# A change to a kernel

A Trainium2 kernel in raw Bass. Each change is traced through the code before it is run; then its result is given, and at the end why.

## The inputs

From the reference program:

~~~python
D_MODEL = 2048
BATCH = 1
SEQ = 256
DEPTH = 1
HEAD_DIM = 128
N_MEM = 256
GRID_W = 64
DIL_PAIRS = ((128, 1), (512, 4), (2048, 16))
A_HEADS_PER_GROUP = 2
A_HEADS = A_HEADS_PER_GROUP * len(DIL_PAIRS)
A_BLOCK = 64
B_Q_HEADS = 6
B_KV_HEADS = 2
B_QBLOCK = 128
ROPE_THETA = 10000.0
C_HEADS = 4
N_BRANCH = 3
REL_BUCKETS = 32
REL_MAX_DIST = 1024
D_FF = -(-8 * D_MODEL // (3 * 256)) * 256
EPS = 1e-6
NEG = -1e30
A_W = A_HEADS * HEAD_DIM
A_OUT_W = A_HEADS_PER_GROUP * HEAD_DIM
B_QW = B_Q_HEADS * HEAD_DIM
B_KVW = B_KV_HEADS * HEAD_DIM
C_W = C_HEADS * HEAD_DIM
IN_SPLITS = (A_W, A_W, A_W, B_QW, B_KVW, B_KVW, C_W, N_BRANCH * D_MODEL)
IN_W = sum(IN_SPLITS)
CHUNK = 64
Q_BLOCK = 2 * CHUNK
MIX_WIDTH = D_MODEL
ATTN_WIDTH = MIX_WIDTH // 2
ATTN_HEADS = 8
ATTN_HEAD_DIM = ATTN_WIDTH // ATTN_HEADS
LRU_WIDTH = MIX_WIDTH - ATTN_WIDTH
LRU_BLOCKS = 8
LRU_BLOCK_DIM = LRU_WIDTH // LRU_BLOCKS
CONV_WIDTH = 4
LRU_C = 8.0
OFF_Q = 0
OFF_K = OFF_Q + ATTN_WIDTH
N_ADA = 6
def setup_inputs(seed=0):
    out = dict(first_inputs(seed))
    for name, value in second_inputs(seed + 1).items():
        if name != "x":
            out[name + "_2"] = value
    return out
def setup_inputs(seed=0):
    import zlib
    import numpy as np
    out = dict(_drawn_inputs(seed))
    spreads = {}
    factors = {'g_mix': 3.485,
     'g_qa': 5.034,
     'g_ka': 5.51,
     'g_qb': 6.414,
     'g_kb': 6.907,
     'g_mem': 5.092,
     'g_qc': 6.806,
     'g_kc': 7.192,
     'conv_b_2': 19.491,
     'lru_b_a_2': 64.0,
     'lru_b_x_2': 64.0,
     'g_attn_out_2': 105.819,
     'g_lru_out_2': 111.903,
     'g_ffn': 5.381,
     'b_ada_2': 4.89,
     'g_mix_2': 3.933,
     'g_ffn_2': 17.398}
    for name, (base, spread) in spreads.items():
        noise = np.random.default_rng([zlib.crc32(name.encode()), seed]).standard_normal(out[name].shape)
        drawn = base * np.exp(spread * noise) if base else spread * noise
        out[name] = __import__('jax').numpy.asarray(drawn.astype(out[name].dtype))
    for name, factor in factors.items():
        out[name] = (out[name] * factor).astype(out[name].dtype)
    return out
~~~

## The kernel

This version passes the check below. Parts that the changes do not touch are left out, as marked.

~~~python
import math
import numpy as np
import concourse.bass as bass
from concourse import mybir
F32 = mybir.dt.float32
F32R = mybir.dt.float32r
U32 = mybir.dt.uint32
ALU = mybir.AluOpType
ACT = mybir.ActivationFunctionType
AX = mybir.AxisListType
P = 128
D = 2048
SEQ = 256
TOK = SEQ // P
KT = D // P
HD = 128
# ... lines 17 to 19 left out
A_HEADS, B_HEADS, B_KV, C_HEADS = 6, 6, 2, 4
ROPE_HEADS = B_HEADS + B_KV
HEADS = A_HEADS + B_HEADS + C_HEADS
# ... lines 23 to 32 left out
TOPK = 16
# ... lines 34 to 41 left out
Q_HEADS = Q_MEM + 2
Q_GATES = Q_HEADS + 8
Q_BRANCH = Q_GATES + 12
Q_WO = Q_BRANCH + 3
Q_FFN = Q_WO + 4
Q_IN2 = Q_FFN + 3 * FF_GROUPS
Q_OUT2 = Q_IN2 + 10
# ... lines 49 to 54 stand in the diff
TURN_AT = {2: 0, 4: 1, 6: 2, 8: 3, 10: 4, 13: 5, 15: 6, 17: 7}
OUTPUT_AT = {3: 0, 5: 1, 7: 2, 9: 3, 12: 4, 14: 5, 16: 6, 18: 7}
OUT_PIECES = [(0, 0), (0, 1), (1, 0), (1, 1), (0, 2), (0, 3), (1, 2), (1, 3)] + [(c, g) for c in (2, 3) for g in range(4)]
OUT_DONE = {5: 0, 7: 1, 11: 2, 15: 3}
C_GMEM, C_GMIX, C_GFFN, C_GMIX2, C_GFFN2 = (16 * i for i in range(5))
# ... lines 60 to 62 left out
C_BA = C_CONVB + 8
C_BX = C_BA + 8
# ... lines 65 to 69 left out
FOLD_MEM, FOLD_X, FOLD_O, FOLD_M, FOLD_FFN, FOLD_MIX2, FOLD_ATT, FOLD_LRU, FOLD_PEER = 0, 4, 8, 11, 15, 19, 23, 25, 27
SIGNALS = {
    "raw_in0": "DMA: piece in slot 0 is loaded (16 each)", "raw_in1": "slot 1", "raw_in2": "slot 2", "raw_in3": "slot 3",
# ... lines 73 to 79 left out
    "hank_in0": "DMA: bias of an even head", "hank_in1": "DMA: bias of an odd head",
    "warm": "ACT: the root's table is loaded", "sq_done": "ACT: sums of squares", "ms_done": "DVE: mean squares",
    "root_done": "ACT: their roots", "rstd_done": "DVE: one over the roots", "xn_done": "ACT: scaled copies",
    "fold_tr": "PE: groups turned", "fold_t": "DVE: groups with gain and shift", "fold_hi": "ACT: groups' leading parts",
    "fold_lo": "DVE: groups' rests", "dve_seq": "DVE: its own earlier instructions",
    "chunk_out": "ACT: chunks out of PSUM", "head_ms": "DVE: heads' mean squares", "head_root": "ACT: their roots",
    "head_n": "DVE: chunks normed", "head_tr": "PE: chunks turned", "head_T": "DVE: turned chunks out of PSUM",
    "att_s": "PE: heads' scores", "att_m": "DVE: maxima", "att_e": "ACT: exponentials (two a head)",
    "att_t": "PE: turned probabilities", "att_p": "DVE: these out of PSUM", "att_v": "PE: outputs",
    "att_o": "DVE: outputs out of PSUM", "cmb_d": "DVE: groups' maxima compared", "cmb_e": "ACT: their exponentials",
    "o_ready": "DVE: dilated groups joined", "gate_st": "DMA: gate chunks in DRAM",
    "gl_in0": "DMA: gate in ring slot 0", "gl_in1": "slot 1", "gl_in2": "slot 2", "gl_in3": "slot 3",
# ... lines 92 to 94 left out
    "bada_in": "DMA: bias of a split", "modrow": "DVE: halves of a split", "mod_st": "DMA: splits in DRAM",
    "modT_in": "DMA: shifts and scales by column", "ga1_in": "DMA: first gate",
# ... lines 97 to 100 left out
    "wf_in": "DMA: forget weights", "wfh": "ACT: their leading part", "wfl": "DVE: and rest", "f_mm": "PE: forget logits",
# ... lines 102 to 120 left out
    "hid_in1": "DMA: back, odd groups", "wc_in0": "DMA: weights of a group, slot 0", "wc_in1": "slot 1",
    "peer_product": "DVE: hidden values times weights", "peer_tr": "PE: turned", "peer_hi": "ACT: leading part",
# ... lines 123 to 125 left out
def program(nc, t):
# ... lines 127 to 133 left out
    XO = 96 * K
# ... lines 135 to 149 left out
    fold = at("fold", [P, 2, 4, SEQ], F32, A + 45 * K)
    probs = at("probs", [P, TOK, SEQ], F32, A + 45 * K)
    probsT = at("probsT", [P, TOK, SEQ], F32, A + 49 * K)
    gst = at("gst", [P, TOK, 512], F32, A + 53 * K)
    obuf = at("obuf", [P, TOK, HEADS, HD], F32, XO)
# ... lines 155 to 158 left out
    oTh = at("oTh", [P, 12, SEQ], F32R, A)
    oTl = at("oTl", [P, 12, SEQ], F32R, A + 12 * K)
    merged = at("merged", [P, TOK, D], F32, A + 24 * K)
    gl = at("gl", [P, 4, TOK, 512], F32, XO)
# ... lines 163 to 245 left out
    negm = small("negm", [P, TOK, HEADS])
    lsum = small("lsum", [P, TOK, HEADS])
    fac = small("fac", [P, TOK, HEADS])
    cmb = small("cmb", [P, 2, TOK, 6])
# ... lines 250 to 252 left out
    ps = nc.alloc_psum_tensor("ps", [P, 8, 512], F32)
    def pair(b):
        return ps[:, b:b + 2, :]
    def quarters(b):
        return ps[:, b:b + 2, :].rearrange("p b (k t) -> p (b k) t", t=SEQ)
    def fold_bank(f):
        if FOLD_ATT <= f < FOLD_LRU:
            return 6
        return 4 if FOLD_M <= f < FOLD_FFN else 4 + 2 * (f % 2)
    bias_d = nc.dram_tensor("bias_scratch", [6, 512], F32, kind="Internal").ap()
    gates_d = nc.dram_tensor("gates_scratch", [12, P, TOK * 512], F32, kind="Internal").ap()
# ... lines 264 to 268 left out
    def sem(name):
        if name not in sems:
            assert name in SIGNALS, name
            sems[name] = nc.alloc_semaphore(name)
        return sems[name]
    raw_in = [sem(f"raw_in{s}") for s in range(4)]
    hi_done, lo_done, piece_used = sem("hi_done"), sem("lo_done"), sem("piece_used")
    head_quads = [0, 2, 3, 4, 5, 6, 7]
    ADA_IN = [sem("ada_in0"), sem("ada_in1")]
    with nc.Block() as block:
        @block.sync
        def _(sp):
# ... lines 281 to 299 left out
            with sp.Fori(2, Q_BRANCH) as n:
                load(t["w_first"], n, n)
            with sp.Fori(0, Q_FFN - Q_BRANCH) as n:
                load(t["w_merge"], n + Q_BRANCH, n)
# ... lines 304 to 316 left out
        def _(pool):
            def rest_piece(q, s):
                pool.wait_ge(hi_done, 4 * q + (s + 1))
                if not isinstance(q, int) or q >= 1:
                    pool.wait_ge(piece_used, 4 * q + (s - 3))
                nc.gpsimd.tensor_tensor(lo[:, s, :], raw[:, s, :], hi[:, s, :].bitcast(F32), ALU.subtract)\
                    .then_inc(lo_done, 1)
# ... lines 324 to 332 left out
            def load_hankel(h):
                if h >= 2:
                    pool.wait_ge(sem("att_s"), h - 1)
                src = bass.AP(bias_d.tensor, h * 512, [[1, P], [1, 384]])
                pool.dma_start(hank[:, h % 2, :], src).then_inc(sem(f"hank_in{h % 2}"), 16)
            load_hankel(0)
            load_hankel(1)
# ... lines 340 to 349 stand in the diff
                rest_piece(Q_BRANCH + 1 + n // 4, n % 4)
            pool.wait_ge(sem("merge"), 4)
            pool.dma_start(x[:], t["x"].rearrange("(k p) d -> p k d", p=P)).then_inc(sem("x_back"), 16)
            pool.wait_ge(piece_used, 4 * Q_WO)
            def ada_piece(a, j, first):
                if not first:
# ... lines 356 to 375 left out
            for k, part in enumerate((0, 1, 3, 4)):
                with nc.allow_non_contiguous_dma(reason="a column of the modulation for each partition"):
                    pool.dma_start(modT[:, k, :], mod_d[part * D:(part + 1) * D].rearrange("(k p) -> p k", p=P))\
# ... lines 379 to 396 left out
            with pool.Fori(0, EARLY - 1) as g:
                for s in range(4):
                    rest_piece(g + (Q_PEER + 1), s)
# ... lines 400 to 429 left out
        def _(act):
# ... lines 431 to 435 left out
            def squares(u, c, src):
                if u and c == 2:
                    nc.scalar.activation(warm[:], ident[:, 0:1], ACT.Sqrt).then_inc(sem("warm"), 1)
                for k in range(TOK):
# ... lines 440 to 442 left out
                    nc.scalar.activation(gst[:, k], src[:, k, 512 * c:512 * c + 512], ACT.Square,
                                         accum_out=sq[:, k, c:c + 1]).then_inc(sem("sq_done"), 1)
            def norm(u, src, f0, dst_t, held=None, between=lambda g: None):
# ... lines 446 to 458 left out
                for g in range(4):
                    fold_hi(f0 + g, dst_t, 4 * g)
# ... lines 461 to 463 left out
            def fold_hi(f, dst, at0):
                act.wait_ge(sem("fold_t"), f + 1)
                nc.scalar.copy(dst[:, at0:at0 + 4, :], fold[:, f % 2]).then_inc(sem("fold_hi"), 1)
            act.wait_ge(sem("ident_in"), 16)
            nc.scalar.activation(warm[:], ident[:, 0:1], ACT.Sqrt).then_inc(sem("warm"), 1)
            for g in range(2):
                round_piece(0, g)
                fold_hi(FOLD_MEM + g, memTh, 4 * g)
# ... lines 472 to 475 left out
            for g in (2, 3):
                fold_hi(FOLD_MEM + g, memTh, 4 * g)
# ... lines 478 to 488 left out
            def memory_out(dst, b):
# ... lines 490 to 492 left out
                ins.then_inc(sem("chunk_out"), 1)
            def between_scales_and_folds():
                round_piece(1, 3)
                act.wait_ge(piece_used, 4)
                memory_out(lambda k: gst[:, k, :], 0)
                round_piece(2, 0)
# ... lines 499 to 508 stand in the diff
                    if n == 1:
                        act.wait_ge(sem("fold_lo"), FOLD_O)
                    if n >= 2:
                        act.wait_ge(sem("head_tr"), n)
                    if n >= 1:
                        nc.scalar.copy(stage[:], pair(2 * (q % 2))).then_inc(sem("chunk_out"), 1)
                    act.wait_ge(sem("head_ms"), n + 1)
                    nc.scalar.activation(hss[:, 1, :], hss[:, 0, :], ACT.Sqrt).then_inc(sem("head_root"), 1)
                elif q == 1:
                    act.wait_ge(sem("bias_st"), 16)
                    memory_out(lambda k: vC[:, k].rearrange("p h d -> p (h d)"), 2)
                else:
# ... lines 521 to 526 stand in the diff
                if s == 3:
                    c = q - Q_GATES
                    if c >= 1:
                        act.wait_ge(sem("gate_st"), 16 * c)
# ... lines 531 to 558 stand in the diff
                if n + 3 < 12:
                    if n >= 1:
                        act.wait_ge(sem("gated"), n)
                    load_gate(n + 3)
                if n % 3 == 1 and n >= 4:
                    fold_hi(FOLD_M + n // 3 - 1, hTh, 4 * (n // 3 - 1))
            nc.scalar.activation(cs[:], cs[:], ACT.Silu).then_inc(sem("cs_done"), 1)
            def ffn_fold_hi(g):
                act.wait_ge(piece_used, 4 * Q_WO + 13 + g)
                fold_hi(FOLD_FFN + g, hTh, 4 * g)
            for n in range(16):
                q, s = divmod(4 * Q_WO + n, 4)
                round_piece(q + 1, s)
                if n == 0:
                    fold_hi(FOLD_M + 3, hTh, 12)
# ... lines 574 to 583 left out
            def silu(g):
                first = isinstance(g, int) and g == 0
                act.wait_ge(piece_used, 4 * Q_FFN + 4 if first else 12 * g + 4 * Q_FFN)
                if first:
# ... lines 588 to 595 left out
            for j in range(8):
                q, s = divmod(4 * Q_FFN + j, 4)
# ... lines 598 to 600 left out
            def ffn_hi(b, to):
                act.wait_ge(sem("ffn_tr"), b + 1)
                nc.scalar.copy(to[:], quarters(4)).then_inc(sem("ffn_hi"), 1)
# ... lines 604 to 623 left out
            def exp2(h):
# ... lines 625 to 627 left out
                for k in range(TOK):
                    keys = P * (k + 1)
                    nc.scalar.activation(probs2[:, h % 2, k, 0:keys], ps[:, 6, SEQ * k:SEQ * k + keys], ACT.Exp,
                                         bias=negm[:, k, h:h + 1], accum_out=lsum[:, k, h:h + 1])\
                        .then_inc(sem("exp2"), 1)
            def attention_squares():
                act.wait_ge(sem("output2"), H2)
                for k in range(TOK):
                    nc.scalar.activation(probs2[:].rearrange("p a b n -> p (a b n)"),
                                         att2[:, k].rearrange("p h d -> p (h d)"), ACT.Square,
                                         accum_out=ssum[:, k:k + 1]).then_inc(sem("ssq2"), 1)
# ... lines 639 to 646 left out
            def lru_gates(n):
                act.wait_ge(sem("lru_mm"), n + 1)
                nc.scalar.activation(uT[:, n, :], ps[:, 6 + n % 2, 0:SEQ], ACT.Sigmoid,
                                     bias=cols[:, C_BA + n:C_BA + n + 1]).then_inc(sem("r_out"), 1)
                if n >= 2:
                    act.wait_ge(sem("i_used"), n - 1)
                nc.scalar.activation(istage[:, n % 2, :], ps[:, 6 + n % 2, SEQ:2 * SEQ], ACT.Sigmoid,
                                     bias=cols[:, C_BX + n:C_BX + n + 1]).then_inc(sem("i_out"), 1)
            def decays(half):
# ... lines 656 to 659 left out
                for n in tiles:
                    nc.scalar.activation(dec[:, n, :], uT[:, n, :], ACT.Exp, scale=spn[:, 0, n:n + 1])\
# ... lines 662 to 665 left out
            def lru_gelu(n):
                act.wait_ge(sem("in_tr"), 7 + n)
                nc.scalar.activation(gyT[:, 4 * n:4 * n + 4, :], quarters(4), ACT.Gelu_apprx_tanh)\
                    .then_inc(sem("gy_T"), 1)
            for c in range(IN_CHUNKS):
                q = Q_IN2 + c
                for s in range(4):
# ... lines 673 to 680 left out
                    if (c, s) == (1, 3):
                        act.wait_ge(sem("lg_abs"), 1)
                        nc.scalar.activation(lgate[:, 1, :], lgate[:, 1, :], ACT.Exp, scale=-1.0)\
                            .then_inc(sem("lg_exp"), 1)
                    if (c, s) == (4, 1):
                        act.wait_ge(sem("lam_n"), 1)
                        nc.scalar.activation(lam[:, 1, :], lam[:, 0, :], ACT.Exp).then_inc(sem("lam_e"), 1)
# ... lines 688 to 699 left out
                    if (c, s) == (9, 1):
                        fold_hi(FOLD_ATT, attTh, 0)
                    if (c, s) == (9, 2):
                        fold_hi(FOLD_ATT + 1, attTh, 4)
                        lru_gelu(0)
                act.wait_ge(piece_used, 4 * q + 4)
                if c in TURNED:
# ... lines 707 to 709 left out
                    if c == 9:
                        act.wait_ge(sem("fold_lo"), FOLD_LRU)
                    if c == 0:
                        act.wait_ge(sem("fold_lo"), FOLD_ATT)
# ... lines 714 to 718 left out
            for n in range(16):
                q, s = divmod(4 * Q_OUT2 + n, 4)
# ... lines 721 to 724 left out
                if n == 2:
                    act.wait_ge(sem("lru_ms"), 1)
                    nc.scalar.activation(lrs[:, 0, :], lrs[:, 0, :], ACT.Sqrt).then_inc(sem("lru_root"), 1)
                    fold_hi(FOLD_LRU, hTh, 8)
                    fold_hi(FOLD_LRU + 1, hTh, 12)
# ... lines 730 to 736 left out
            for c in range(4):
# ... lines 738 to 743 left out
                else:
                    act.wait_ge(sem("fold_lo"), FOLD_PEER + 4)
# ... lines 746 to 764 left out
            def choice_exp(s):
                if s == 0:
                    act.wait_ge(sem("wexp_in"), 1)
                    nc.scalar.activation(picks[:, :, 2], picks[:, :, 2], ACT.Exp).then_inc(sem("wexp"), 1)
# ... lines 769 to 785 left out
            def peer_hi(b, u):
                act.wait_ge(sem("peer_tr"), b + 1)
                nc.scalar.copy(pactTh[:, u], quarters(4)).then_inc(sem("peer_hi"), 1)
# ... lines 789 to 820 left out
        def _(dve):
# ... lines 822 to 827 left out
            def rest_piece(q, s):
                dve.wait_ge(hi_done, 4 * q + (s + 1))
                if not isinstance(q, int) or q >= 1:
                    dve.wait_ge(piece_used, 4 * q + (s - 3))
                V.tensor_tensor(lo[:, s, :], raw[:, s, :], hi[:, s, :].bitcast(F32), ALU.subtract).then_inc(lo_done, 1)
            def rest_quad(q):
                for s in range(4):
                    rest_piece(q, s)
            def fold_lo(f, dst, at0):
                dve.wait_ge(sem("fold_hi"), f + 1)
                V.tensor_tensor(dst[0][:, at0:at0 + 4, :], fold[:, f % 2], dst[1][:, at0:at0 + 4, :].bitcast(F32),
                                ALU.subtract).then_inc(sem("fold_lo"), 1)
            def fold_ready(f, turned):
                if turned is not None:
                    dve.wait_ge(sem("fold_tr"), turned)
                if f >= 2:
                    dve.wait_ge(sem("fold_hi"), f - 1)
                    dve.wait_ge(sem("fold_lo"), f - 1)
# ... lines 846 to 856 left out
            def folds(u, f0, scale_at, shift, scale_tile=None, between=lambda g: None):
                src = cols if scale_tile is None else scale_tile
                th, tl = (memTh, memTl) if u == 0 else (hTh, hTl)
                for g in range(4):
                    f = f0 + g
                    turned = f + 1 if f < FOLD_LRU else f - 1
                    fold_ready(f, turned)
                    for k in range(4):
                        kt = 4 * g + k
                        col = src[:, scale_at + kt:scale_at + kt + 1]
                        if shift is None:
                            ins = V.tensor_scalar(fold[:, f % 2, k], quarters(fold_bank(f))[:, k], col, None, ALU.mult)
                        else:
                            ins = V.tensor_scalar(fold[:, f % 2, k], quarters(fold_bank(f))[:, k], col,
                                                  modT[:, shift, kt:kt + 1], ALU.mult, ALU.add)
                    ins.then_inc(sem("fold_t"), 1)
                    if g >= 1:
                        fold_lo(f - 1, (tl, th), 4 * g - 4)
                        between(g - 1)
                fold_lo(f0 + 3, (tl, th), 12)
# ... lines 877 to 879 left out
            for g in range(4):
                f = FOLD_MEM + g
                fold_ready(f, f + 1)
                for k in range(4):
                    ins = V.tensor_scalar(fold[:, f % 2, k], quarters(fold_bank(f))[:, k],
                                          cols[:, C_GMEM + 4 * g + k:C_GMEM + 4 * g + k + 1], None, ALU.mult)
                ins.then_inc(sem("fold_t"), 1)
                if g < 2:
                    rest_piece(0, g)
                    fold_lo(f, (memTl, memTh), 4 * g)
                if g == 1:
                    rest_piece(0, 2)
            fold_lo(FOLD_MEM + 2, (memTl, memTh), 8)
            rest_piece(0, 3)
            fold_lo(FOLD_MEM + 3, (memTl, memTh), 12)
            mean_squares(0)
            rest_piece(1, 0)
            one_over_root(0)
            rest_piece(1, 1)
# ... lines 899 to 902 left out
            rest_piece(1, 2)
            rest_piece(1, 3)
            rest_piece(2, 0)
            folds(1, FOLD_X, C_GMIX, None, between=lambda g: rest_piece(2, 1) if g == 0 else None)
            rest_piece(2, 2)
            def head_norm(q):
                n = head_quads.index(q)
                dve.wait_ge(sem("chunk_out"), q + 1)
                if q == 0:
                    dve.wait_ge(sem("fold_lo"), FOLD_O)
                h8 = (gst if q == 0 else stage)[:].rearrange("p k (h d) -> p (k h) d", d=HD)
                s8 = stage2[:].rearrange("p k (h d) -> p (k h) d", d=HD)
                step(V.tensor_tensor(s8, h8, h8, ALU.mult))
                step(V.tensor_reduce(hss[:, 0, :], s8, AX.X, ALU.add))
                V.tensor_scalar(hss[:, 0, :], hss[:, 0, :], 1.0 / HD, EPS, ALU.mult, ALU.add)\
                    .then_inc(sem("head_ms"), 1)
                dve.wait_ge(sem("head_root"), n + 1)
                step(V.reciprocal(hss[:, 2, :], hss[:, 1, :]))
                rs = hss[:, 2, :].rearrange("p (h o) -> p h o", o=1).to_broadcast([P, 8, HD])
                if q < 6:
                    V.tensor_tensor(h8, h8, rs, ALU.mult).then_inc(sem("head_n"), 1)
                    return
                step(V.tensor_tensor(h8, h8, rs, ALU.mult))
                for k in range(TOK):
                    hk = stage[:, k, :].rearrange("p (h d) -> p h d", d=HD)
                    sk = stage2[:, k, :].rearrange("p (h d) -> p h d", d=HD)
                    runs = [(0, 4, 0)] if q == 6 else [(0, 2, 0), (2, 4, 1)]
                    for a, b, g in runs:
                        gain = gb[:, g, :].rearrange("p (o d) -> p o d", o=1).to_broadcast([P, b - a, HD])
                        step(V.tensor_tensor(hk[:, a:b], hk[:, a:b], gain, ALU.mult))
                    sin = rope[:, 1, k, :].rearrange("p (o d e) -> p o d e", o=1, e=2)
                    cos = rope[:, 0, k, :].rearrange("p (o d) -> p o d", o=1).to_broadcast([P, 4, HD])
                    h4 = stage[:, k, :].rearrange("p (h d e) -> p h d e", d=HD // 2, e=2)
                    s4 = stage2[:, k, :].rearrange("p (h d e) -> p h d e", d=HD // 2, e=2)
                    for e in range(2):
                        step(V.tensor_tensor(s4[:, :, :, e], h4[:, :, :, 1 - e],
                                             sin[:, :, :, e].to_broadcast([P, 4, HD // 2]), ALU.mult))
                    step(V.tensor_tensor(hk, hk, cos, ALU.mult))
                    ins = V.tensor_tensor(hk, hk, sk, ALU.add)
                ins.then_inc(sem("head_n"), 1)
            def head_out(q):
                n = head_quads.index(q)
                if q == 0:
                    dve.wait_ge(sem("bias_st"), 16)
                dve.wait_ge(sem("head_tr"), n + 1)
                for k in range(4):
                    src = quarters(4)[:, k]
                    if q == 0:
                        ins = V.tensor_scalar(kcT[:, k], src, cols[:, C_HEAD + 16 + k:C_HEAD + 17 + k], None, ALU.mult)
                        continue
                    h = 4 * (q - 2) + k
                    if h < 16:
                        scale = 1.0 if 6 <= h < 12 else SCALE
                        ins = V.tensor_scalar(qkT[:, h], src, cols[:, C_HEAD + h:C_HEAD + h + 1], scale,
                                              ALU.mult, ALU.mult)
# ... lines 958 to 972 stand in the diff
            e4 = cmb[:, 1].rearrange("p k (g j) -> p k g j", j=2)
            def group_maxima():
                step(V.tensor_tensor(cmx[:, 0], nA[:, :, 0], nA[:, :, 1], ALU.min))
                step(V.tensor_tensor(cmx[:, 0], cmx[:, 0], nA[:, :, 2], ALU.min))
                for g in range(3):
                    ins = V.tensor_tensor(d4[:, :, g], cmx[:, 0], nA[:, :, g], ALU.subtract)
                ins.then_inc(sem("cmb_d"), 1)
            def join_groups():
                dve.wait_ge(sem("cmb_e"), 1)
# ... lines 982 to 989 left out
                for k in range(TOK):
                    f6 = fac[:, k, 0:6].rearrange("p (h o) -> p h o", o=1).to_broadcast([P, 6, HD])
                    ins = V.tensor_tensor(obuf[:, k, 0:6], obuf[:, k, 0:6], f6, ALU.mult)
                step(ins)
# ... lines 994 to 1003 stand in the diff
                                    ALU.max, negate=True).then_inc(sem("att_m"), 1)
                elif part == 1:
                    dve.wait_ge(sem("att_t"), h + 1)
                    V.tensor_copy(probsT[:].rearrange("p k n -> p (k n)"), ps[:, 5, :]).then_inc(sem("att_p"), 1)
                else:
                    dve.wait_ge(sem("att_v"), h + 1)
                    if h < A_HEADS:
                        V.tensor_copy(obuf[:, :, h, :], ps[:, 6, 0:SEQ].rearrange("p (k d) -> p k d", d=HD))\
                            .then_inc(sem("att_o"), 1)
                    else:
                        step(V.reciprocal(fac[:, :, h:h + 1], lsum[:, :, h:h + 1]))
                        for k in range(TOK):
# ... lines 1016 to 1032 stand in the diff
                    .then_inc(sem("gated"), 1)
                dve.wait_ge(sem("gated"), n + 1)
                if part == 1:
                    step(V.tensor_tensor(mt0[:], mt0[:], mt1[:], ALU.add))
                if part == 2:
# ... lines 1038 to 1040 left out
            def fold_merged(j):
                f = FOLD_M + j
                fold_ready(f, f + 1)
                V.tensor_scalar(fold[:, f % 2], quarters(fold_bank(f)), 0.5, None, ALU.mult).then_inc(sem("fold_t"), 1)
                fold_lo(f, (hTl, hTh), 4 * j)
# ... lines 1046 to 1049 left out
            def ada_piece(a, j, u, first):
                dve.wait_ge(ADA_IN[j % 2], 64 * a + 16 * (j // 2 + 1))
                acc = adaacc[:, u]
                for k in range(2):
# ... lines 1054 to 1056 left out
                    if not (first and m == 0):
# ... lines 1058 to 1071 left out
            def ffn_fold(g):
                f = FOLD_FFN + g
                fold_ready(f, f + 1)
                for k in range(4):
                    kt = 4 * g + k
                    ins = V.tensor_scalar(fold[:, f % 2, k], quarters(fold_bank(f))[:, k],
                                          cols[:, C_GFFN + kt:C_GFFN + kt + 1], None, ALU.mult)
                ins.then_inc(sem("fold_t"), 1)
            dve.wait_ge(sem("cs_done"), 1)
            dve.wait_ge(lo_done, 4 * (Q_WO + 1))
            for n in range(16):
                q, s = divmod(4 * Q_WO + n, 4)
# ... lines 1084 to 1089 left out
                rest_piece(q + 1, s)
                if n == 0:
                    fold_merged(3)
                if n >= 13:
                    fold_lo(FOLD_FFN + n - 13, (hTl, hTh), 4 * (n - 13))
# ... lines 1095 to 1100 left out
            fold_lo(FOLD_FFN + 3, (hTl, hTh), 12)
# ... lines 1102 to 1108 left out
            def ffn_lo(b, to, lead):
                dve.wait_ge(sem("ffn_hi"), b + 1)
                V.tensor_tensor(to[:], quarters(4), lead[:].bitcast(F32), ALU.subtract).then_inc(sem("ffn_lo"), 1)
# ... lines 1112 to 1117 left out
            for j in range(8):
                q, s = divmod(4 * Q_FFN + j, 4)
                rest_piece(q + 1, s)
# ... lines 1121 to 1124 left out
            def ffn_group(b, u):
                for j in range(12):
                    if j >= 8:
                        ffn_down(b, j - 8, 12 * b + (4 * Q_FFN + 8 + j + 1))
                    rest_piece(3 * b + (Q_FFN + 3 + j // 4), j % 4)
# ... lines 1130 to 1144 left out
            for j in range(4):
                ffn_down(FF_GROUPS - 1, j, 4 * Q_IN2 - 3 + j)
                if j < 3:
                    rest_piece(Q_IN2, j)
# ... lines 1149 to 1153 left out
            folds(3, FOLD_MIX2, 0, 0, gmod, between=lambda g: rest_piece(Q_IN2, 3) if g == 0 else None)
# ... lines 1155 to 1199 left out
            def fold_attention(g):
                f = FOLD_ATT + g
                fold_ready(f, f + 1)
                for k in range(4):
                    col = cols[:, C_GATT + 4 * g + k:C_GATT + 4 * g + k + 1]
                    ins = V.tensor_scalar(fold[:, f % 2, k], quarters(fold_bank(f))[:, k], col, None, ALU.mult)
                ins.then_inc(sem("fold_t"), 1)
                fold_lo(f, (attTl, attTh), 4 * g)
            for c in range(IN_CHUNKS):
                for s in range(4):
                    i = 4 * (c - 3) + s
                    if (c, s) != (9, 3):
                        rest_piece(Q_IN2 + c + 1, s)
# ... lines 1213 to 1247 left out
                    if (c, s) == (6, 3):
                        dve.wait_ge(sem("fold_tr"), FOLD_ATT)
# ... lines 1250 to 1256 left out
                    if c in (7, 8) and s == 0:
                        n = c - 7
                        dve.wait_ge(sem("in_tr"), 5 + n)
                        V.tensor_copy(lxT[:, 4 * n:4 * n + 4, 3:3 + SEQ], quarters(4)).then_inc(sem("lx_T"), 1)
# ... lines 1261 to 1289 left out
            for n in range(16):
# ... lines 1291 to 1313 left out
                for g in range(2 if n == 2 else 0):
# ... lines 1315 to 1320 left out
                    ins.then_inc(sem("fold_t"), 1)
# ... lines 1322 to 1325 left out
            def pq_turned(c):
                dve.wait_ge(sem("pq_tr"), c + 1)
                V.tensor_copy(pqT[:, 4 * c:4 * c + 4, :], quarters(4)).then_inc(sem("pq_T"), 1)
            def scores_out(c):
                dve.wait_ge(sem("key_scores"), c + 1)
                if c == 0:
                    dve.wait_ge(sem("fold_tr"), FOLD_PEER + 4 - 2)
# ... lines 1333 to 1366 left out
            for k in range(TOK):
                pairs = top[:, k].rearrange("p (h e) n -> p h e n", e=2)
                first = pairs[:, :, 0].rearrange("p h (n o) -> p h n o", o=1).to_broadcast([P, 8, TOPK, TOPK])
# ... lines 1370 to 1401 left out
            def one_hots(i, v, first):
                if not first:
# ... lines 1404 to 1426 left out
            def peer_lo(b, u):
                dve.wait_ge(sem("peer_hi"), b + 1)
                V.tensor_tensor(pactTl[:, u], quarters(4), pactTh[:, u].bitcast(F32), ALU.subtract)\
# ... lines 1430 to 1439 left out
            for j in range(4):
                rest_piece(Q_PEER + EARLY, j)
# ... lines 1442 to 1446 left out
            def down_group(b, u, m):
                for j in range(4):
                    if j == 2:
                        peer_lo(b + 1, 1 - u)
                    rest_piece(b + (Q_PEER + EARLY + 1), j)
# ... lines 1452 to 1457 left out
            for b in (EARLY - 3, EARLY - 2):
                for j in range(4):
                    if j == 2 and b == EARLY - 3:
                        peer_lo(b + 1, 1)
                    rest_piece(b + (Q_PEER + EARLY + 1), j)
# ... lines 1463 to 1466 left out
            with dve.Fori(EARLY - 1, PEER_GROUPS - 1) as b:
                for j in range(8):
                    if j >= 4:
                        peer_down(b, j - 4, 8 * b + (4 * Q_PEER + 4 + j + 1))
                    rest_piece(2 * b + (Q_PEER + 2 + j // 4), j % 4)
# ... lines 1472 to 1494 left out
        def _(pe):
# ... lines 1496 to 1500 left out
            def wide_piece(q, s, b, th=None, tl=None):
                th, tl = (hTh, hTl) if th is None else (th, tl)
                pe.wait_ge(lo_done, 4 * q + (s + 1))
                for k in range(4):
                    for m in range(TOK):
                        ins = split_products(ps[:, b + m, :], th, tl,
                                             (slice(None), 4 * s + k, slice(P * m, P * m + P)), s,
                                             slice(512 * k, 512 * k + 512), s == 0 and k == 0, s == 3 and k == 3)
                ins.then_inc(piece_used, 1)
# ... lines 1510 to 1516 left out
            def turn(b, tiles):
                for k in range(4):
                    for m in range(TOK):
                        ins = T.transpose(quarters(b)[:, k, P * m:P * m + P], tiles(k, m), ident[:])
                return ins
            def fold_turn(f, tiles):
                free = f if FOLD_M <= f < FOLD_FFN else f - 1
                if free >= 1:
                    pe.wait_ge(sem("fold_t"), free)
                turn(fold_bank(f), tiles).then_inc(sem("fold_tr"), 1)
            def norm_turn(f0, g, src, u):
# ... lines 1528 to 1531 left out
                fold_turn(f0 + g, lambda k, m: src[:, m, P * (4 * g + k):P * (4 * g + k) + P])
            def normed_quad(f0, src, u, q, b):
                for g in range(3):
                    norm_turn(f0, g, src, u)
                for s in range(4):
                    pe.wait_ge(sem("fold_lo"), f0 + s + 1)
                    wide_piece(q, s, b)
# ... lines 1539 to 1541 left out
            def bias_by_distance(s):
                if s == 3:
                    pe.wait_ge(sem("const_in"), 16 * 10)
                    pe.wait_ge(sem("fold_t"), FOLD_X)
# ... lines 1546 to 1548 left out
            for s in range(4):
                pe.wait_ge(sem("fold_lo"), FOLD_MEM + s + 1)
                wide_piece(0, s, 0, memTh, memTl)
# ... lines 1552 to 1555 left out
            for s in range(4):
                wide_piece(1, s, 2, memTh, memTl)
# ... lines 1558 to 1564 left out
            def head_turn(q):
                n = head_quads.index(q)
                pe.wait_ge(sem("head_n"), n + 1)
                if n >= 1:
                    pe.wait_ge(sem("head_T"), n)
                else:
# ... lines 1571 to 1596 stand in the diff
                        pe.wait_ge(sem("head_T"), 7)
                    if h >= 1:
                        pe.wait_ge(sem("att_e"), 2 * h)
                    if h < A_HEADS:
                        pe.wait_ge(sem(f"hank_in{h % 2}"), 16 * (h // 2 + 1))
                    for m in range(TOK):
                        keys = kcT[:, h - 12] if ki is None else qkT[:, ki]
                        out = ps[:, 4, SEQ * m:SEQ * m + SEQ]
                        ins = T.matmul(out, qkT[:, qi, P * m:P * m + P], keys, start=True, stop=h >= A_HEADS)
                        if h < A_HEADS:
# ... lines 1607 to 1609 left out
                elif part == 1:
                    pe.wait_ge(sem("att_e"), 2 * h + 2)
                    if h >= 1:
                        pe.wait_ge(sem("att_p"), h)
                    for m in range(TOK):
                        for k in range(TOK):
                            ins = T.transpose(ps[:, 5, SEQ * k + P * m:SEQ * k + P * m + P],
                                              probs[:, m, P * k:P * k + P], ident[:])
# ... lines 1618 to 1625 stand in the diff
                        for k in range(TOK):
                            val = vC[:, k, vi] if ki is None else vAB[:, k, vi]
# ... lines 1628 to 1638 stand in the diff
            for n in range(12):
                q, s = divmod(4 * Q_BRANCH + n, 4)
                j, part = divmod(n, 3)
                if j == 0:
                    pe.wait_ge(sem("fold_lo"), FOLD_O + part + 1)
                if n == 2:
                    pe.wait_ge(sem("fold_t"), FOLD_M)
                pe.wait_ge(lo_done, 4 * q + s + 1)
                if part == 0 and j >= 1:
                    pe.wait_ge(sem("gated"), 3 * j - 1)
                if part == 2 and j >= 1:
                    pe.wait_ge(sem("gated"), 3 * j)
# ... lines 1651 to 1656 stand in the diff
                ins.then_inc(piece_used, 1)
                if part == 1 and j >= 1:
                    merged_turn(j - 1)
            def ada_sum(a, b, u):
# ... lines 1661 to 1665 left out
            def ffn_in_turn(g):
                pe.wait_ge(sem("wo_out"), g + 1)
                if g == 0:
                    pe.wait_ge(sem("gated"), 12)
                fold_turn(FOLD_FFN + g, lambda k, m: x[:, m, P * (4 * g + k):P * (4 * g + k) + P])
            for n in range(16):
                q, s = divmod(4 * Q_WO + n, 4)
                c = q - Q_WO
                if s == 0 and c < 2:
                    pe.wait_ge(sem("gated"), 10 + c)
                elif s == 0:
                    pe.wait_ge(sem("wo_out"), c - 1)
                if c == 0:
                    pe.wait_ge(sem("fold_lo"), FOLD_M + s + 1)
                wide_piece(q, s, 2 * (c % 2))
# ... lines 1681 to 1694 left out
            for s in range(4):
                pe.wait_ge(sem("fold_lo"), FOLD_FFN + s + 1)
                wide_piece(Q_FFN, s, 0)
                if s == 0:
                    ffn_in_turn(3)
                if s == 1:
                    pe.wait_ge(sem("fold_t"), FOLD_FFN + 3)
                    ada_sum(0, 6, 0)
            pe.wait_ge(sem("wo_out"), 4)
            for s in range(4):
                wide_piece(Q_FFN + 1, s, 2)
            pe.wait_ge(sem("modrow"), 2)
            pe.wait_ge(sem("fold_t"), FOLD_MIX2)
            def ffn_group(b, u):
                for j in range(12):
# ... lines 1710 to 1717 left out
                    if j < 8:
                        wide_piece(q, s, 0 if j < 4 else 2)
# ... lines 1720 to 1739 left out
            def in_turn(c):
                n = TURNED.index(c)
                pe.wait_ge(sem("in_out"), c + 1)
                if n == 0:
                    pe.wait_ge(sem("fold_t"), FOLD_ATT)
                elif n <= 4:
                    pe.wait_ge(sem("qk_T"), n)
                elif n <= 6:
# ... lines 1748 to 1803 left out
            def attention_turn(g):
# ... lines 1805 to 1807 left out
                else:
                    pe.wait_ge(sem("fold_t"), FOLD_ATT + 1)
                turn(fold_bank(FOLD_ATT + g), lambda k, m: att2[:, m, 4 * g + k]).then_inc(sem("fold_tr"), 1)
            for c in range(IN_CHUNKS):
# ... lines 1812 to 1816 left out
                for s in range(4):
                    i = 4 * (c - 3) + s
                    wide_piece(Q_IN2 + c, s, 2 * (c % 2))
# ... lines 1820 to 1842 left out
            for n, (c, g) in enumerate(OUT_PIECES):
# ... lines 1844 to 1846 left out
                if c == 0:
                    pe.wait_ge(sem("fold_lo"), FOLD_ATT + g + 1)
# ... lines 1849 to 1860 left out
            def pq_turn(c):
                pe.wait_ge(sem("pq_out"), c + 1)
                if c == 0:
                    pe.wait_ge(sem("out2"), 4)
                    pe.wait_ge(sem("fold_t"), FOLD_PEER + 4)
# ... lines 1866 to 2008 left out
def kernel(**inputs):
# ... lines 2010 to 2017 left out
    first = np.concatenate([_wide(w_mem)] + [_wide(a) for a in (
# ... lines 2019 to 2068 left out
~~~

## The check

Each version is built for the chip and then run in the instruction-level simulator with its race detector on. The run must end, and the outputs must be finite and agree with the reference within bounds. A version can fail by a data race, a semaphore race, a deadlock, NaN or inf, wrong values, a read of memory that it has not written, or a refusal by the build. The simulator fills memory that was never written with NaN and refuses most reads of bytes that still belong to an earlier tile. The race detector takes semaphore waits and drains, with what follows from them, as order. Queue order serves between TensorE's matmuls and transposes, except in the row-tile case below; on another engine it does not order a compute instruction's write after an earlier compute instruction's read, whatever the distance. It also counts as data races, when nothing orders them, two engines on one PSUM bank and 32-partition quadrant, reads included; two matmuls from different row tiles of one tiling mode into one bank and quadrant; and two Pool instructions in which different Q7 cores both read or both write the same 16 partitions, the cores being counted from each operand's start partition. A wait on an engine's compute instruction covers its earlier compute instructions. Most reads of SBUF or PSUM bytes last written under another tensor's name are refused, padding included.

## Change 1, to the kernel above

~~~diff
--- before.py
+++ after.py
@@ -49,6 +49,8 @@
 Q_PQ = Q_OUT2 + 4
 Q_PEER = Q_PQ + 4
 QUADS = Q_PEER + 2 * PEER_GROUPS
+HEAD_SLOTS = 3 * HEADS
+AHEAD = 4
 IN_CHUNKS = 10
 TURNED = (0, 1, 3, 4, 6, 7, 8, 9)
 SCORES_AT = {1: 0, 3: 1, 5: 2, 7: 3, 9: 4, 12: 5, 14: 6, 16: 7}
@@ -340,10 +342,11 @@
             def store_gates(c):
                 pool.wait_ge(sem("chunk_out"), Q_GATES + c + 1)
                 pool.dma_start(gates_d[c], gst[:].rearrange("p k n -> p (k n)")).then_inc(sem("gate_st"), 16)
-            for n in range(48):
-                if n % 3 == 0 and n // 3 + 2 < A_HEADS:
-                    load_hankel(n // 3 + 2)
-                if n % 4 == 3:
+            for n in range(-AHEAD, 48):
+                slot = n + AHEAD
+                if slot % 3 == 0 and slot // 3 + 2 < A_HEADS:
+                    load_hankel(slot // 3 + 2)
+                if n >= 0 and n % 4 == 3:
                     store_gates(n // 4)
             pool.wait_ge(lo_done, 4 * (Q_BRANCH + 1))
             for n in range(12):
@@ -499,10 +502,25 @@
                 round_piece(2, 1)
             norm(1, x, FOLD_X, hTh, between_scales_and_folds)
             round_piece(2, 2)
+            def attention_exp(slot):
+                if slot % 3 == 0 and slot < HEAD_SLOTS:
+                    h = slot // 3
+                    act.wait_ge(sem("att_m"), h + 1)
+                    if h >= 1:
+                        act.wait_ge(sem("att_t"), h)
+                    for k in range(TOK):
+                        nc.scalar.activation(probs[:, k, :], ps[:, 4, SEQ * k:SEQ * k + SEQ], ACT.Exp,
+                                             bias=negm[:, k, h:h + 1], accum_out=lsum[:, k, h:h + 1])\
+                            .then_inc(sem("att_e"), 1)
+                if slot == 19:
+                    act.wait_ge(sem("cmb_d"), 1)
+                    nc.scalar.activation(cmb[:, 1], cmb[:, 0], ACT.Exp).then_inc(sem("cmb_e"), 1)
             for q in range(Q_GATES):
                 if q >= 1:
                     for s in range(3 if q == 1 else 0, 4):
                         round_piece(q + 1, s)
+                        if q == Q_GATES - 1 and s < 3:
+                            attention_exp(s)
                 act.wait_ge(piece_used, 4 * q + 4)
                 if q in head_quads:
                     n = head_quads.index(q)
@@ -521,6 +539,12 @@
                     dst = vAB[:, :, 4 * (q - 8):4 * (q - 8) + 4, :]
                     src = pair(2 * (q % 2)).rearrange("p k (h d) -> p k h d", d=HD)
                     nc.scalar.copy(dst, src).then_inc(sem("chunk_out"), 1)
+                    if q == Q_GATES - 1:
+                        attention_exp(3)
+            def load_gate(n):
+                j, part = divmod(n, 3)
+                act.dma_start(gl[:, n % 4].rearrange("p k n -> p (k n)"), gates_d[4 * part + j])\
+                    .then_inc(sem(f"gl_in{n % 4}"), 16)
             for n in range(48):
                 q, s = divmod(4 * Q_GATES + n, 4)
                 round_piece(q + 1, s)
@@ -531,28 +555,16 @@
                     act.wait_ge(piece_used, 4 * q + 4)
                     nc.scalar.activation(gst[:], pair(2 * (q % 2)), ACT.Tanh, scale=0.5)\
                         .then_inc(sem("chunk_out"), 1)
-                if n % 3 == 0:
-                    h = n // 3
-                    act.wait_ge(sem("att_m"), h + 1)
-                    if h >= 1:
-                        act.wait_ge(sem("att_t"), h)
-                    for k in range(TOK):
-                        nc.scalar.activation(probs[:, k, :], ps[:, 4, SEQ * k:SEQ * k + SEQ], ACT.Exp,
-                                             bias=negm[:, k, h:h + 1], accum_out=lsum[:, k, h:h + 1])\
-                            .then_inc(sem("att_e"), 1)
-                if n == 19:
-                    act.wait_ge(sem("cmb_d"), 1)
-                    nc.scalar.activation(cmb[:, 1], cmb[:, 0], ACT.Exp).then_inc(sem("cmb_e"), 1)
-            for f in range(3):
-                fold_hi(FOLD_O + f, oTh, 4 * f)
-            def load_gate(n):
-                j, part = divmod(n, 3)
-                act.dma_start(gl[:, n % 4].rearrange("p k n -> p (k n)"), gates_d[4 * part + j])\
-                    .then_inc(sem(f"gl_in{n % 4}"), 16)
+                attention_exp(n + AHEAD)
+                if n >= 48 - AHEAD and n < 47:
+                    f = FOLD_O + n - (48 - AHEAD)
+                    fold_hi(f, oTh, 4 * (f - FOLD_O))
+                if n == 46:
+                    act.wait_ge(sem("gate_st"), 16 * 9)
+                    act.wait_ge(sem("fold_tr"), FOLD_M)
+                    for first in range(3):
+                        load_gate(first)
             act.wait_ge(sem("gate_st"), 16 * 12)
-            act.wait_ge(sem("fold_tr"), FOLD_M)
-            for n in range(3):
-                load_gate(n)
             for n in range(12):
                 q, s = divmod(4 * Q_BRANCH + n, 4)
                 round_piece(q + 1, s)
@@ -958,15 +970,6 @@
                     else:
                         ins = V.tensor_scalar(qkT[:, h], src, SCALE if h < 22 else 1.0, None, ALU.mult)
                 ins.then_inc(sem("head_T"), 1)
-            for q in range(Q_GATES):
-                if q == 1:
-                    rest_piece(2, 3)
-                if q >= 2:
-                    rest_quad(q + 1)
-                if q - 1 in head_quads:
-                    head_out(q - 1)
-                if q in head_quads:
-                    head_norm(q)
             nA = negm[:, :, 0:6].rearrange("p k (g j) -> p k g j", j=2)
             lA = lsum[:, :, 0:6].rearrange("p k (g j) -> p k g j", j=2)
             d4 = cmb[:, 0].rearrange("p k (g j) -> p k g j", j=2)
@@ -994,10 +997,8 @@
                 step(V.tensor_tensor(obuf[:, :, 4:6, :], obuf[:, :, 4:6, :], obuf[:, :, 2:4, :], ALU.add))
                 V.tensor_tensor(obuf[:, :, 4:6, :], obuf[:, :, 4:6, :], obuf[:, :, 0:2, :], ALU.add)\
                     .then_inc(sem("o_ready"), 1)
-            for n in range(48):
-                q, s = divmod(4 * Q_GATES + n, 4)
-                rest_piece(q + 1, s)
-                h, part = divmod(n, 3)
+            def attention_part(slot):
+                h, part = divmod(slot, 3)
                 if part == 0:
                     dve.wait_ge(sem("att_s"), h + 1)
                     V.tensor_reduce(negm[:, :, h:h + 1], ps[:, 4, :].rearrange("p (k n) -> p k n", n=SEQ), AX.X,
@@ -1016,17 +1017,37 @@
                             ins = V.tensor_scalar(obuf[:, k, h, :], ps[:, 6, HD * k:HD * k + HD], fac[:, k, h:h + 1],
                                                   None, ALU.mult)
                         ins.then_inc(sem("att_o"), 1)
-                if n == 18:
+                if slot == 18:
                     group_maxima()
-                if n == 20:
+                if slot == 20:
                     join_groups()
-            for f in range(FOLD_O, FOLD_M):
-                fold_ready(f, f + 1)
-                V.tensor_copy(fold[:, f % 2], quarters(fold_bank(f))).then_inc(sem("fold_t"), 1)
-                fold_lo(f, (oTl, oTh), 4 * (f - FOLD_O))
+            for q in range(Q_GATES):
+                if q == 1:
+                    rest_piece(2, 3)
+                if q >= 2:
+                    for s in range(4):
+                        rest_piece(q + 1, s)
+                        if q == Q_GATES - 1:
+                            attention_part(s)
+                if q - 1 in head_quads:
+                    head_out(q - 1)
+                if q in head_quads:
+                    head_norm(q)
+            for n in range(48):
+                q, s = divmod(4 * Q_GATES + n, 4)
+                rest_piece(q + 1, s)
+                if n + AHEAD < HEAD_SLOTS:
+                    attention_part(n + AHEAD)
+                elif n < 47:
+                    f = FOLD_O + n - (48 - AHEAD)
+                    fold_ready(f, f + 1)
+                    V.tensor_copy(fold[:, f % 2], quarters(fold_bank(f))).then_inc(sem("fold_t"), 1)
+                    fold_lo(f, (oTl, oTh), 4 * (f - FOLD_O))
             def merge(j, part):
                 n = 3 * j + part
                 dve.wait_ge(sem(f"gl_in{n % 4}"), 16 * (n // 4 + 1))
+                if n == 1:
+                    dve.wait_ge(sem("gate_st"), 16 * 12)
                 dve.wait_ge(piece_used, 4 * Q_BRANCH + n + 1)
                 to, banks = (mt0, mt1, mt1)[part], (0, 2, 6)[part]
                 V.scalar_tensor_tensor(to[:], gl[:, n % 4], 1.0, pair(banks), ALU.add, ALU.mult)\
@@ -1571,26 +1592,11 @@
                     pe.wait_ge(sem("fold_t"), FOLD_O)
                 src = gst if n == 0 else stage
                 turn(4, lambda k, m: src[:, m, HD * k:HD * k + HD]).then_inc(sem("head_tr"), 1)
-            for q in range(1, Q_GATES):
-                if q >= 2:
-                    if q == 2:
-                        pe.wait_ge(sem("fold_lo"), FOLD_O)
-                    pe.wait_ge(sem("chunk_out"), q - 1)
-                    for s in range(4):
-                        wide_piece(q, s, 2 * (q % 2))
-                        if (q, s) == (2, 1):
-                            head_turn(0)
-                if q >= 2 and q - 1 in head_quads:
-                    head_turn(q - 1)
             heads = [(h, 6 + h, h) for h in range(6)]
             heads += [(16 + j, 22 + j // 3, 6 + j // 3) for j in range(B_HEADS)]
             heads += [(12 + j, None, j) for j in range(C_HEADS)]
-            for n in range(48):
-                q, s = divmod(4 * Q_GATES + n, 4)
-                if s == 0:
-                    pe.wait_ge(sem("chunk_out"), q - 1)
-                wide_piece(q, s, 2 * (q % 2))
-                h, part = divmod(n, 3)
+            def attention_products(slot):
+                h, part = divmod(slot, 3)
                 qi, ki, vi = heads[h]
                 if part == 0:
                     if h == 0:
@@ -1618,8 +1624,8 @@
                     ins.then_inc(sem("att_t"), 1)
                 else:
                     pe.wait_ge(sem("att_p"), h + 1)
-                    if h == 0:
-                        pe.wait_ge(sem("chunk_out"), Q_GATES)
+                    if h in (0, 4):
+                        pe.wait_ge(sem("chunk_out"), Q_GATES - 1 if h == 0 else Q_GATES)
                     if h >= 1:
                         pe.wait_ge(sem("att_o"), h)
                     for m in range(TOK):
@@ -1628,11 +1634,32 @@
                             ins = T.matmul(ps[:, 6, HD * m:HD * m + HD], probsT[:, k, P * m:P * m + P], val,
                                            start=k == 0, stop=k == 1)
                     ins.then_inc(sem("att_v"), 1)
-            pe.wait_ge(sem("o_ready"), 1)
-            pe.wait_ge(sem("att_o"), HEADS)
-            for f in range(FOLD_O, FOLD_M):
-                fold_turn(f, lambda k, m: obuf[:, m, 4 + 4 * (f - FOLD_O) + k])
-            pe.wait_ge(sem("chunk_out"), Q_BRANCH)
+            for q in range(1, Q_GATES):
+                if q >= 2:
+                    if q == 2:
+                        pe.wait_ge(sem("fold_lo"), FOLD_O)
+                    pe.wait_ge(sem("chunk_out"), q - 1)
+                    for s in range(4):
+                        wide_piece(q, s, 2 * (q % 2))
+                        if (q, s) == (2, 1):
+                            head_turn(0)
+                        if q == Q_GATES - 1:
+                            attention_products(s)
+                if q >= 2 and q - 1 in head_quads:
+                    head_turn(q - 1)
+            for n in range(48):
+                q, s = divmod(4 * Q_GATES + n, 4)
+                if s == 0:
+                    pe.wait_ge(sem("chunk_out"), q - 1)
+                wide_piece(q, s, 2 * (q % 2))
+                if n + AHEAD < HEAD_SLOTS:
+                    attention_products(n + AHEAD)
+                elif n < 47:
+                    f = FOLD_O + n - (48 - AHEAD)
+                    pe.wait_ge(sem("o_ready"), 1)
+                    pe.wait_ge(sem("att_o"), HEADS)
+                    fold_turn(f, lambda k, m: obuf[:, m, 4 + 4 * (f - FOLD_O) + k])
+            pe.wait_ge(sem("chunk_out"), Q_BRANCH - 1)
             def merged_turn(j):
                 pe.wait_ge(sem("merge"), j + 1)
                 fold_turn(FOLD_M + j, lambda k, m: merged[:, m, P * (4 * j + k):P * (4 * j + k) + P])
@@ -1651,6 +1678,8 @@
                 for k in range(4):
                     kt = 4 * part + k
                     b = 0 if kt < 2 else 2 if kt < 8 else 6
+                    if n == 0 and kt == 2:
+                        pe.wait_ge(sem("chunk_out"), Q_BRANCH)
                     for m in range(TOK):
                         ins = split_products(ps[:, b + m, :], oTh, oTl, (slice(None), kt, slice(P * m, P * m + P)), s,
                                              slice(512 * k, 512 * k + 512), kt in (0, 2, 8), kt in (1, 7, 11))
~~~

### Trace

1. Hunks in order.
- Constants: HEAD_SLOTS = 48, AHEAD = 4.
- Pool: loop runs n = -4..47; hankel loads follow slot n+4, gate stores stay at n%4==3.
- ACT: `attention_exp(slot)` factored out; slots 0..2 inside q = Q_GATES-1, slot 3 after its chunk copy. `load_gate` moved up.
- ACT gate loop: exp for slot n+4, `fold_hi` of FOLD_O groups at n = 44..46, three `load_gate` calls at n = 46 behind `gate_st` 144 and `fold_tr` 11.
- DVE: head loop moved below `attention_part`; slots 0..3 in the last head quad; folds at n = 44..46; `merge` gains a `gate_st` 192 wait at n==1.
- PE: `attention_products` moved likewise; value waits split over h 0 and 4; fold turns at n = 44..46; wait `Q_BRANCH - 1`, then `Q_BRANCH` at n==0, kt==2.
Buffers: probs, probsT, fold, obuf, gl, gst, oTh/oTl; banks 0..7.

2. Numbers. head_quads ends at 7 and `vAB[:, :, 4 * (q - 8)...]` fills at q = 8 and 9, with eight value heads, so Q_GATES = 10 and Q_BRANCH = 22. Slots 0..3 run in q = 9. Slot 47 runs at n = 43. No slot is skipped or doubled on PE, DVE or ACT.

3. Does the q = 9 stretch deadlock? `round_piece`'s body is left out; `rest_piece(10,s)` needs piece_used 37+s, which is wide(9,s), and a slot of `hi` can be rewritten no earlier.
- s=0: PE wide(9,0), scores, att_s 1. ACT round(10,0), then waits att_m 1. DVE rest(10,0), reduce, att_m 1. ACT exp gives att_e 2.
- s=1: PE wide(9,1) gives 38, waits att_e 2, turns, att_t 1. ACT round(10,1); DVE rest(10,1), att_p 1.
- s=2: PE waits att_p 1 and chunk_out 9, att_v 1; DVE copies to obuf.
- s=3: PE wide(9,3) gives 40 before slot 3; att_s 2. ACT round(10,3), copy, chunk_out 10, then exp(3) on att_m 2 and att_t 1. DVE's att_m 2 needs only rest(10,3) and att_s 2.
At n=0 PE needs chunk_out 9 and, in slot 4, att_e 4, which ACT issues before its n=0 piece. No cycle.

4. Are the inputs of slot 0 complete? `pe.wait_ge(sem("head_T"), 7)` stands for h == 0. DVE issues `head_out(7)` at q=8, after rest(9,*), and it needs head_tr 7, which PE issues at the end of q=8. So all seven turned quads precede the scores, and banks 4,5 are already read out.

5. Values. h = 0..3 use vi 0..3, written at q = 8, which is chunk_out 9 = `Q_GATES - 1`. h=4 at slot 14 waits 10; h=5 and the B heads (vi 6, 7) come later on the same queue. C heads use vC, chunk_out 2. Every value head is covered.

6. Does early attention overwrite live bytes? probs sits on fold slot 0 and probsT on slot 1; ACT had `fold_lo` FOLD_O at its n==1, after X's last fold. obuf (XO) is first written at slot 2, behind att_v 1. That follows head_turn(7) on PE, which waited head_n 7, so DVE's reads in `head_norm` and PE's reads of stage are ordered before it even if left-out tensors lie there. A DVE write after a DVE read needs such an order, from a wait or an explicit drain, and here the chain exists.

7. Banks. q=9 uses 2,3; attention uses 4,5,6. Bank 4 rewritten for h: att_e 2h, and ACT had waited att_m. Bank 5: att_p h. Bank 6: att_o h. ACT's copy of q=9 touches 2,3 only. No two engines share a bank unordered here.

8. Hankel ring. Slot 0 loads head 2 after att_s 1, slot 3 head 3 after att_s 2, slot 6 (n=2) head 4 after att_s 3, slot 9 (n=5) head 5 after att_s 4. Store 0 sits at n=3 and needs chunk_out 11 from ACT n=3. Does PE need load 5 before that? Head 5 is slot 15, n=11, so no. Left unshifted, these loads would lag; shifted, they do not. Each hank_in increment is awaited by PE before its next load can start.

9. Middle. Slot 18 at n=14: `group_maxima`, after negm of heads 0..5. Slot 19 at n=15: ACT waits cmb_d. Slot 20 at n=16: DVE waits cmb_e, and heads 0..5 have reached obuf. ACT reaches slot 19 with needs met: rest(13,·) and cmb_d do not wait on ACT's n=15 exp.

10. Folds at n=44..46. PE n=44: wide(21,0), o_ready, att_o 16 (DVE n=43), fold_turn(8) on fold_t 7 into banks 4,5. Bank 4's last reader: att_e 32 was awaited in slot 46; bank 5: att_p 16 in slot 47. n=45: f=9 into 6,7 after att_o 16. n=46: f=10 into 4,5 on fold_t 9, which is f=8's copy out.
DVE f=8 waits fold_tr 9, so PE's reads of probs are over; f=9 likewise for probsT. fold_lo(8) waits fold_hi 9, which ACT issues at n=44 on fold_t 9. No cycle: ACT's round(22,0) needs piece 85, already given by wide(21,0).

11. New hazard: oTh/oTl are now written while wide(21,1..3) still read hTh/hTl. Do they share bytes? Their placement is left out, but in the merge loop `fold_hi(FOLD_M + ..., hTh, ...)` and `fold_lo(f, (hTl, hTh), ...)` run while later branch pieces read oTh/oTl, as in the version that passes. So they must be disjoint. Q, K and V tensors, if under oTh, were last read by slot 47, before fold_tr 9.

12. gl over obuf. ACT n=46 waits `fold_tr` 11: all three turns of obuf are complete, and they had waited o_ready and att_o 16. Loads 0,1,2 read gates_d[0], [4], [8]. Stores cannot overlap, since ACT waits `gate_st` 16c before rewriting gst; 144 therefore means exactly stores 0..8, each with its full 16, as the Trainium skill's DMA page demands for landed data. load_gate(3) and later follow the retained wait for 192.

13. gst versus merge. Store 11 may still read gst when merge 0 runs. merge 0 writes mt0 only; mt1 is first written at n=1, behind `gate_st` 192. The addresses of mt0 and mt1 are left out; the placed wait suits mt1 lying on gst. Whether mt0 touches gst cannot be read from the print, so a small doubt stays. Merge 2 and `merged` follow the wait.

14. Branch start. q=20 used banks 0,1 (chunk_out 21 awaited), q=21 banks 2,3. n=0 writes bank 0 for kt 0,1, then waits chunk_out 22 before kt==2 enters bank 2. ACT's tanh at n=47 needs piece 88 and `gate_st` 176 (stores 0..10), so no cycle.

15. Pool's start at lo_done 92: DVE still supplies rest(22,0..3) in n=44..47, and Pool alone continues after that. The count is unchanged.

16. Weighing: no failure follows from the printed lines. The riskiest new access is the early gl load over obuf and out of DRAM, closed by `fold_tr` FOLD_M and `gate_st` 16*9; the remaining doubt is mt0's address. The forecast is a pass.

Verdict before the run: it passes the check (chance of passing: 87 in 100).

### Result

The version passed the check. It also gave the right result on a Trainium2 chip.

## Why change 1 passed

A near version failed with a data race:

~~~text
RaceCondition: Single-core race (core 0)
WRITE(mt1_80) without proper synchronization with prior op READ(gst_69) that updates gate_st to 192, but this WRITE only waited on gate_st >= 176. The prior op is SDMA packets on SWDGE queue 0 (qPoolDynamic) engines 0,1,2,3,4,5,6,7,8,9,10,11,12,13,14,15 (#28 on engine 0).
Prior Instruction I-483 :  PL DMACopy wait:S[chunk_out]>=22 out=[dt.float32@gates_scratch_set+1441792:[[1024, 128], [1, 1024]]] in=[dt.float32@gst_69_set:[[1024, 128], [1, 1024]]] queue=qPoolDynamic mode=Copy oob_is_err=True cce_op=AluOpType.bypass single_packet=False ant_dge_precooked=False  update:S[gate_st]+=16
[cut]
~~~

From that version to this one:

~~~diff
--- before.py
+++ after.py
@@ -1047,4 +1047,6 @@
                 n = 3 * j + part
                 dve.wait_ge(sem(f"gl_in{n % 4}"), 16 * (n // 4 + 1))
+                if n == 1:
+                    dve.wait_ge(sem("gate_st"), 16 * 12)
                 dve.wait_ge(piece_used, 4 * Q_BRANCH + n + 1)
                 to, banks = (mt0, mt1, mt1)[part], (0, 2, 6)[part]
~~~

The place that nearly broke is `merge(0, 1)`. The older code had ACT wait for `gate_st` 192 before any gate load, so every `gl_in` wait implied that all twelve stores had read gst. The change issues loads 0 to 2 at n == 46, before store 11 exists. At n == 1 DVE's `gl_in1` wait therefore says nothing about store 11.

The near version lacks `if n == 1: dve.wait_ge(sem("gate_st"), 16 * 12)`. Its message names WRITE(mt1_80) against READ(gst_69) by the Pool copy that waits `chunk_out` >= 22, which is store 11: 10 + 11 + 1. The write was covered only to 176. That is 16 * 11, ACT's wait before the last tanh, and it likely reaches DVE through `chunk_out` 22, PE's wait at kt == 2 and `piece_used`.

The added wait raises 176 to 192 before mt1's first write. The deciding rule comes from the message and the Trainium skill's DMA page: only the full increment shows that a DMA has finished. `merge(0, 0)` writes mt0 without this wait, and the pass shows that the checker finds no conflict there.

The trace in hindsight. The forecast was right, and step 13 decided it by tying mt1's first write to `gate_st` 192. Its open doubt, "Whether mt0 touches gst", is settled for the checker by the pass.
Step 9 is right that rest(13,·), which `wide_piece(13, 3)` needs, does not wait on ACT's n = 15 exponentials. It leaves out that DVE's n = 14 also does `rest_piece(14, 2)` before `cmb_d`.
Step 12 reads the count 144 rightly but misses that it is already passed: ACT's wait for c = 10, at n = 43, already required 160, so stores 0 to 9 had landed and the 144 wait adds nothing. Step 16's "`gate_st` 16*9" names that same inert line, and ranks this load above the mt1 write, where the near version failed.
Step 11 is false in "Their placement is left out" as far as oTh and oTl go: they are printed at `A` and `A + 12 * K`. It rested on the left-out placements of hTh and hTl; step 13 on those of mt0 and mt1; step 3 on the left-out `round_piece`.

To carry over. When loads are issued earlier than a wait that used to precede them, list every later writer that relied on that wait through the loads' semaphores. Check each for buffers that the last pending DMA still reads.
